# A change to a kernel

A Trainium2 kernel in Tile. Each change is traced through the code before it is run; then its result is given, and at the end why.

## The inputs

From the reference program:

~~~python
D_MODEL = 1024
BATCH = 1
SEQ = 256
DEPTH = 2
CONV_CH = 512
N_HEADS = 8
HEAD_DIM = 64
ATTN_CH = N_HEADS * HEAD_DIM
D_MIX = CONV_CH + ATTN_CH
D_IN = 2 * CONV_CH + 3 * ATTN_CH
CONV_K = 31
GRID_W = 64
WIN_R = 8
WIN_C = 16
Q_CB = 16
N_CB = GRID_W // Q_CB
BAND_C = Q_CB + WIN_C
D_FF = 2816
N_EXPERTS = 8
TOP_K = 2
D_FF_EXPERT = 3584
MOE_BLK = 128
N_DENSE = (DEPTH + 1) // 2
N_MOE = DEPTH // 2
D_PLE = 256
LN_EPS = 1e-5
DEEPNORM_ALPHA = (2.0 * DEPTH) ** 0.25
DEEPNORM_BETA = (8.0 * DEPTH) ** -0.25
CTX_LEN = 256
ATT_HEADS = 8
ATT_KV_HEADS = 2
ATT_HEAD_DIM = 64
ATT_WIDTH = ATT_HEADS * ATT_HEAD_DIM
KV_WIDTH = ATT_KV_HEADS * ATT_HEAD_DIM
WINDOW = 128
BLOCK = 128
ROPE_BASE = 10000.0
M_HEADS = 4
M_HEAD_DIM = 128
M_WIDTH = M_HEADS * M_HEAD_DIM
CONV_K_2 = 5
CHUNK = 128
N_DIR = 2
MIX_WIDTH = ATT_WIDTH + M_WIDTH
EPS = 1e-6
IN_COLS = 2 * ATT_WIDTH + 2 * KV_WIDTH + 5 * M_WIDTH + 2 * N_DIR * M_HEADS
_drawn_inputs = setup_inputs
def setup_inputs(seed=0):
    out = dict(first_inputs(seed))
    for name, value in second_inputs(seed + 1).items():
        if name != "x":
            out[name + "_2"] = value
    return out
def setup_inputs(seed=0):
    import zlib
    import numpy as np
    out = dict(_drawn_inputs(seed))
    spreads = {}
    factors = {'b_in': 4.811,
     'conv_b': 4.771,
     'conv_ln_g': 8.0,
     'conv_ln_b': 8.0,
     'rpb': 8.0,
     'ple_gate_b': 8.0,
     'b_ada_2': 5.401,
     'norm_g_2': 8.0,
     'conv_b_2': 176.654,
     'sink_2': 8.0,
     'head_g_2': 8.0,
     'final_g_2': 23.657}
    for name, (base, spread) in spreads.items():
        noise = np.random.default_rng([zlib.crc32(name.encode()), seed]).standard_normal(out[name].shape)
        drawn = base * np.exp(spread * noise) if base else spread * noise
        out[name] = __import__('jax').numpy.asarray(drawn.astype(out[name].dtype))
    for name, factor in factors.items():
        out[name] = (out[name] * factor).astype(out[name].dtype)
    return out
~~~

## The kernel

This version passes the check below. Parts that the changes do not touch are left out, as marked.

~~~python
import math
from contextlib import ExitStack, contextmanager
import numpy as np
import concourse.bass as bass
import concourse.tile as tile
from concourse import mybir
from concourse.bass import ds
F32 = mybir.dt.float32
F32R = mybir.dt.float32r
BF = mybir.dt.bfloat16
I32 = mybir.dt.int32
AF = mybir.ActivationFunctionType
ALU = mybir.AluOpType
AX = mybir.AxisListType.X
PSUM = bass.MemoryType.PSUM
P = 128
T = 256
D = 1024
DEPTH = 2
ALPHA = (2.0 * DEPTH) ** 0.25
NEG = -1e30
CAPS = [256, 128, 128, 128, 128, 64, 64, 64]
FF = 2816
FE = 3584
NE = 8
# ... lines 26 to 84 left out
        packs.append(np.concatenate(cols, axis=1))
# ... lines 86 to 100 left out
COL_AT = {}
def _columns(inp):
    parts, off = [], 0
    def add(name, v):
        nonlocal off
        parts.append(v)
        COL_AT[name] = off
        off += v.shape[1]
    def vec(name, v):
        add(name, np.ascontiguousarray(np.asarray(v).reshape(-1, P).T))
# ... lines 111 to 132 left out
class Kern:
    def __init__(self, ctx, tc, A, out, dump=None, upto=None):
        self.ctx, self.tc, self.nc, self.A, self.out = ctx, tc, tc.nc, A, out
        self.dump = dump or (lambda *a: None)
        self.upto = upto
        e = ctx.enter_context
        self.cst = e(tc.tile_pool(name="cst", bufs=1))
        self.sm = e(tc.tile_pool(name="sm", bufs=4))
        self.ps = e(tc.tile_pool(name="ps", bufs=1, space=PSUM))
    @contextmanager
    def phase(self, name, nraw, nhl, nx, nrow):
        self.nraw, self.nhl, self.nx, self.nrow = nraw, nhl, nx, nrow
        with self.tc.tile_pool(name="wp" + name, bufs=1) as self.wp, self.tc.tile_pool(name="big" + name, bufs=1) as self.big:
            yield
    def bank(self, tag, name):
        bufs = {"a": 4, "b": 2, "c": 2}[tag]
        return self.ps.tile([P, 512], F32, name=name, tag=tag, bufs=bufs)
    def small(self, shape, name, dt=F32):
        return self.sm.tile(shape, dt, name=name, tag=name)
    def C(self, name):
        which, o, n = CONST_AT[name]
        return (self.const2 if which else self.const)[:, o:o + n]
    def col(self, name, k, n=1):
        o = COL_AT[name] + k
        return self.cols[:, o:o + n]
    def wraw(self, src, k, n, rows=None):
        t = self.wp.tile([P, 2048], F32, name="wraw", tag="wraw", bufs=self.nraw)
        v = t[:, :k * n].rearrange("p (k n) -> p k n", n=n)
        self.nc.sync.dma_start(v, src)
        return v
    def wsplit(self, raw, k, n):
        nc = self.nc
        hi = self.wp.tile([P, 2048], F32R, name="whi", tag="whi", bufs=self.nhl)[:, :k * n].rearrange("p (k n) -> p k n", n=n)
        lo = self.wp.tile([P, 2048], F32R, name="wlo", tag="wlo", bufs=self.nhl)[:, :k * n].rearrange("p (k n) -> p k n", n=n)
        step = max(1, 1024 // n)
        for a in range(0, k, step):
            b = min(k, a + step)
            nc.scalar.activation(hi[:, a:b], raw[:, a:b], AF.Copy)
            nc.vector.tensor_sub(lo[:, a:b], raw[:, a:b], hi[:, a:b])
        return hi, lo
    def wload(self, w2d, k0, kn, c0, n):
        src = w2d[k0 * P:(k0 + kn) * P, c0:c0 + n].rearrange("(k p) n -> p k n", p=P)
        raw = self.wraw(src, kn, n)
        return self.wsplit(raw, kn, n)
    def mm3(self, ps, ahi, alo, bhi, blo, start, stop):
        mm = self.nc.tensor.matmul
        mm(ps, ahi, bhi, start=start, stop=False)
        mm(ps, ahi, blo, start=False, stop=False)
        mm(ps, alo, bhi, start=False, stop=stop)
    def split(self, hi, lo, src, hi_engine="act"):
        if hi_engine == "act":
            self.nc.scalar.activation(hi, src, AF.Copy)
        else:
            self.nc.vector.tensor_copy(hi, src)
        self.nc.vector.tensor_sub(lo, src, hi)
    def rsqrt(self, v, n, name, pool=None):
# ... lines 189 to 191 left out
        else:
            y, t = pool.tile([P, n], F32, name=name + "_y"), pool.tile([P, n], F32, name=name + "_t")
        nc.vector.tensor_scalar(t.bitcast(I32), v.bitcast(I32), 1, None, op0=ALU.logical_shift_right)
        nc.vector.tensor_scalar(y.bitcast(I32), t.bitcast(I32), -1.0, float(0x5F3759DF), op0=ALU.mult, op1=ALU.add)
        for _ in range(3):
# ... lines 197 to 200 left out
    def row(self, v, n=1024):
        t = self.big.tile([P, n], F32, name="row", tag=f"row{n}", bufs=self.nrow if n == 1024 else 1)
        self.nc.gpsimd.dma_start(t, bass.AP(tensor=v.tensor, offset=v.offset, ap=[[0, P], [1, n]]))
        return t
    def setup(self):
        nc, A = self.nc, self.A
        self.x_in = self.xp.tile([P, 2, D], F32, name="xin", tag="z", bufs=2)
        for t in range(2):
            nc.sync.dma_start(self.x_in[:, t], A["x"][0, t * P:(t + 1) * P])
        self.const = self.cst.tile(list(CONST.shape), F32, name="const")
        _, o, n = CONST_AT["ident"]
        nc.scalar.dma_start(self.const[:, o:o + n], A["consts"][:, o:o + n])
        self.cols = self.cst.tile(list(A["cols"].shape), F32, name="cols")
        nc.scalar.dma_start(self.cols, A["cols"])
        nc.scalar.dma_start(self.const[:, n:], A["consts"][:, n:])
        self.wr = self.cst.tile([P, 8, 8], F32, name="wr")
        nc.scalar.dma_start(self.wr, A["w_router"][0].rearrange("(k p) e -> p k e", p=P))
        self.ident = self.C("ident")
        self.ones = self.cst.tile([P, P], F32, name="ones")
        nc.vector.memset(self.ones, 1.0)
        self.om = self.cst.tile([P, P], F32, name="om")
        nc.vector.memset(self.om, 1.0 / 512)
        self.identb = self.cst.tile([P, P], BF, name="identb")
        nc.vector.tensor_copy(self.identb, self.ident)
        self.mb = self.cst.tile([P, 2, P], BF, name="mb")
        nc.vector.tensor_copy(self.mb[:, 0], self.C("m_le"))
        nc.vector.tensor_copy(self.mb[:, 1], self.C("m_ge"))
    def ln_hat(self, z, xhat):
        nc = self.nc
        st = self.small([P, 2, 6], "ln_st")
        for s in range(2):
            nc.vector.bn_stats(st[:, s], z[:, s * 512:(s + 1) * 512])
        mv = self.small([P, 2], "ln_mv")
        nc.vector.bn_aggr(mv, st)
        v = self.small([P, 1], "ln_v")
        nc.vector.tensor_scalar(v, mv[:, 1:2], 1e-5, None, op0=ALU.add)
        r = self.rsqrt(v, 1, "ln")
        nc.vector.tensor_scalar(xhat, z, mv[:, 0:1], r, op0=ALU.subtract, op1=ALU.mult)
    def to_T(self, xhat, gcol, bcol, keep=False):
        nc = self.nc
        hi = self.big.tile([P, 8, T], F32R, name="xhi", tag="xhi", bufs=self.nx)
        lo = self.big.tile([P, 8, T], F32R, name="xlo", tag="xlo", bufs=self.nx)
        full = self.keep_pool.tile([P, 8, T], F32, name="xfull") if keep else None
        for j in range(4):
# ... lines 245 to 249 left out
            f = full[:, 2 * j:2 * j + 2] if keep else self.big.tile([P, 2, T], F32, name="xTf", tag="xTf")
# ... lines 251 to 257 left out
    def affine_rows(self, h, g, b):
        nc = self.nc
        gr, br = self.row(g), self.row(b)
        for t in range(2):
            nc.vector.tensor_mul(h[:, t], h[:, t], gr)
            nc.vector.tensor_add(h[:, t], h[:, t], br)
    def wstat(self, ps, hi, lo, xhi, xlo, kk, k, start, stop, cols):
        mm = self.nc.tensor.matmul
        mm(ps, hi[:, kk, cols], xhi[:, k], start=start, stop=False)
        mm(ps, hi[:, kk, cols], xlo[:, k], start=False, stop=False)
        mm(ps, lo[:, kk, cols], xhi[:, k], start=False, stop=stop)
    def gemm_T(self, w2d, c0, n, xhi, xlo, evict, tag="a"):
        for p0 in range(0, n, 256):
            pn = min(256, n - p0)
            hi, lo = self.wload(w2d, 0, 8, c0 + p0, pn)
            pt = self.bank(tag, "gT")
            for bb in range(pn // P):
                ps = pt[:, bb * 256:(bb + 1) * 256]
                for k in range(8):
                    self.wstat(ps, hi, lo, xhi, xlo, k, k, k == 0, k == 7, slice(bb * P, (bb + 1) * P))
                evict(p0 // P + bb, ps)
    def gemm_tok(self, w2d, c0, n, xhi, xlo, evict, tag="a", K=8):
        pts = [self.bank(tag, "gk") for _ in range(2)]
        per = 2048 // n
# ... lines 282 to 292 left out
    def ln_T(self, z, g, b, gname, bname, keep=False, T_=True):
        for t in range(2):
            self.ln_hat(z[:, t], z[:, t])
        r = (None, None, None)
        if T_:
            r = self.to_T(z, lambda k: self.col(gname, k), lambda k: self.col(bname, k), keep)
        self.affine_rows(z, g, b)
        return r
    def first(self):
        nc, A, tc = self.nc, self.A, self.tc
        h = self.x_in
        hi, lo, _ = self.ln_T(h, A["ln_in_g"], A["ln_in_b"], "ln_in_g", "ln_in_b")
        self.dump("h0", h)
        for i in range(DEPTH):
            mhi, mlo = self.mixer(i, hi, lo)
            z = self.xp.tile([P, 2, D], F32, name="z1", tag="z", bufs=2)
# ... lines 309 to 311 left out
            for n in range(2):
                def ev(t, ps, n=n):
                    nc.vector.tensor_add(z[:, t, n * 512:(n + 1) * 512], ps, h[:, t, n * 512:(n + 1) * 512])
                self.gemm_tok(A["w_out"][i], n * 512, 512, mhi, mlo, ev)
            h = z
            with tc.tile_pool(name=f"route{i}", bufs=1) as self.keep_pool:
# ... lines 318 to 320 left out
            z = self.xp.tile([P, 2, D], F32, name="z2", tag="z", bufs=2)
# ... lines 322 to 332 left out
    def mixer(self, i, hi, lo):
        nc, A, tc = self.nc, self.A, self.tc
        w = A["w_in"][i]
        mhi = self.big.tile([P, 8, T], F32R, name="mhi", tag="xhi", bufs=2)
        mlo = self.big.tile([P, 8, T], F32R, name="mlo", tag="xlo", bufs=2)
        with tc.tile_pool(name=f"mix{i}", bufs=1) as mp:
            bias = mp.tile([P, 2, 8, 128], F32, name="bias")
# ... lines 340 to 343 left out
            sig = mp.tile([P, 4, T], F32, name="sig")
            u = mp.tile([P, 4, T + 30], F32, name="u", tag="u")
            nc.gpsimd.memset(u, 0.0)
            q = mp.tile([P, 4, T], F32, name="q")
            k = mp.tile([P, 4, T], F32, name="k")
            vb = mp.tile([P, 4, 512], F32, name="vb")
            vrow = mp.tile([P, 512], F32, name="vrow")
# ... lines 351 to 357 left out
            y = mp.tile([P, 4, T], F32, name="y")
# ... lines 359 to 370 left out
            v = mp.tile([P, 2, 512], F32, name="v", tag="sig")
# ... lines 372 to 382 left out
            sq = mp.tile([P, 4, T], F32, name="sq", tag="u")
# ... lines 384 to 387 left out
            var = mp.tile([P, T], F32, name="var")
# ... lines 389 to 396 left out
            for jp in range(2):
                s = mp.tile([P, 8, 128], F32, name="s", bufs=2)
# ... lines 399 to 414 left out
                nc.vector.tensor_reduce(mx, s, axis=AX, op=ALU.max, negate=True)
                sums = self.small([P, 8], "asum")
                for h in range(8):
                    nc.scalar.activation(s[:, h], s[:, h], AF.Exp, bias=mx[:, h:h + 1], accum_out=sums[:, h:h + 1])
                nc.vector.reciprocal(sums, sums)
                nc.vector.tensor_mul(s, s, sums[:, :, None].to_broadcast([P, 8, 128]))
                pT = mp.tile([P, 8, P], F32, name="pT")
# ... lines 422 to 433 left out
                for b in range(4):
                    src = po[:, b * P:(b + 1) * P].rearrange("p (j r c) -> p r j c", j=2, r=4)
                    dst = lambda tl: tl[:, 4 + b].rearrange("p (r j c) -> p r j c", r=4, j=4)[:, :, jp * 2:jp * 2 + 2]
                    nc.scalar.activation(dst(mhi), src, AF.Copy)
                    nc.vector.tensor_sub(dst(mlo), src, dst(mhi))
# ... lines 439 to 441 left out
    def ple(self, i, hi, lo, h, z):
        nc, A, tc = self.nc, self.A, self.tc
        with tc.tile_pool(name=f"ple{i}", bufs=1) as pp:
            pt_in = pp.tile([P, 2, 256], F32, name="p_in")
# ... lines 446 to 450 left out
            phi = pp.tile([P, 2, T], F32R, name="phi")
            plo = pp.tile([P, 2, T], F32R, name="plo")
            self.split(phi.rearrange("p k t -> p (k t)"), plo.rearrange("p k t -> p (k t)"), pt)
            e = pp.tile([P, 2, D], F32, name="e")
            gb = self.row(A["ple_gate_b"][i])
            for n in range(2):
                sl = slice(n * 512, (n + 1) * 512)
                def ev(t, ps):
                    nc.vector.tensor_add(e[:, t, sl], ps, gb[:, sl])
                    nc.scalar.activation(e[:, t, sl], e[:, t, sl], AF.Sigmoid)
                self.gemm_tok(A["ple_gate_w"][i], n * 512, 512, hi, lo, ev)
                def ev2(t, ps):
                    nc.vector.tensor_mul(e[:, t, sl], ps, e[:, t, sl])
                    nc.vector.scalar_tensor_tensor(z[:, t, sl], h[:, t, sl], ALPHA, e[:, t, sl],
                                                   op0=ALU.mult, op1=ALU.add)
                self.gemm_tok(A["ple_w"][i], n * 512, 512, phi, plo, ev2, K=2)
    def ffn_pass(self, pool, w1, w3, w2, hi, lo, nff, evict):
        nc = self.nc
        acc = [[self.bank("a", "acc") for _ in range(2)] for _ in range(2)]
        nchunk = nff // 256
        prev = None
        def down(c, ghi, glo, b0):
            whi, wlo = self.wsplit(self.wraw(w2(c * 2, 2), 2, 1024), 2, 1024)
            for kk in range(2):
                f = c * 2 + kk
                for t in range(2):
                    for n in range(2):
                        self.mm3(acc[t][n], ghi[:, b0 + kk, t * P:(t + 1) * P], glo[:, b0 + kk, t * P:(t + 1) * P],
                                 whi[:, kk, n * 512:(n + 1) * 512], wlo[:, kk, n * 512:(n + 1) * 512],
                                 start=(f == 0), stop=(f == nff // P - 1))
        for c in range(nchunk):
            ws = [self.wsplit(self.wraw(w(c * 256, 256), 8, 256), 8, 256) for w in (w1, w3)]
            if c % 2 == 0:
                ghi = pool.tile([P, 4, T], F32R, name="ghi", bufs=2)
                glo = pool.tile([P, 4, T], F32R, name="glo", bufs=2)
            for bb in range(2):
                b = c % 2 * 2 + bb
                pt = self.bank("b", "hps")
                for m in range(2):
                    for k in range(8):
                        wh, wl = ws[m]
                        self.wstat(pt[:, m * 256:(m + 1) * 256], wh, wl, hi, lo, k, k, k == 0, k == 7,
                                   slice(bb * P, (bb + 1) * P))
                s = pool.tile([P, T], F32, name="silu", bufs=2)
                nc.scalar.activation(s, pt[:, :256], AF.Silu)
                g = pool.tile([P, T], F32, name="gg", bufs=2)
                nc.vector.tensor_mul(g, s, pt[:, 256:])
                self.split(ghi[:, b], glo[:, b], g)
            if prev is not None:
                down(*prev)
            prev = (c, ghi, glo, c % 2 * 2)
        down(*prev)
        for t in range(2):
            for n in range(2):
                evict(t, n, acc[t][n])
    def ffn(self, hi, lo, z):
        nc, A = self.nc, self.A
        with self.tc.tile_pool(name="ffn", bufs=1) as pool:
            def up(w):
                return lambda c0, n: w[0][:, c0:c0 + n].rearrange("(k p) n -> p k n", p=P)
            def w2(f, kn):
                return A["ffn_w2"][0][f * P:(f + kn) * P].rearrange("(k p) n -> p k n", p=P)
            def ev(t, n, ps):
                sl = slice(n * 512, (n + 1) * 512)
                nc.vector.tensor_add(z[:, t, sl], z[:, t, sl], ps)
            self.ffn_pass(pool, up(A["ffn_w1"]), up(A["ffn_w3"]), w2, hi, lo, FF, ev)
    def router(self, full):
        nc = self.nc
        rt = self.keep_pool
        lg = rt.tile([P, 2, 8], F32, name="lg")
# ... lines 521 to 525 left out
        V = nc.vector
        lt8 = self.C("lt8").rearrange("p (a b) -> p a b", a=8)
        eid = self.C("eid")
        c1 = rt.tile([P, 2, 8, 8], F32, name="c1")
        c2 = rt.tile([P, 2, 8, 8], F32, name="c2")
        rank = rt.tile([P, 2, 8], F32, name="rank")
# ... lines 532 to 538 left out
        sel = rt.tile([P, 2, 8], F32, name="sel")
        V.tensor_scalar(sel, rank, 1.0, None, op0=ALU.is_le)
        pt = self.bank("c", "ppos")
        mm = nc.tensor.matmul
        before = self.C("before")
# ... lines 544 to 548 left out
        place = rt.tile([P, 2, 8], F32, name="place")
        V.scalar_tensor_tensor(place, pt[:, :16].rearrange("p (t e) -> p t e", t=2), 1.0, sel, op0=ALU.add, op1=ALU.mult)
        cnt = rt.tile([P, 8], F32, name="cnt")
        V.tensor_copy(cnt, pt[:, 16:24])
        d1 = rt.tile([P, 8, 8], F32, name="d1")
        d2 = rt.tile([P, 8, 8], F32, name="d2")
# ... lines 555 to 559 left out
        at = rt.tile([P, 8], F32, name="at")
        V.tensor_reduce(at, d1, axis=AX, op=ALU.add)
        oh = rt.tile([P, 8, 8], F32, name="oh")
        V.tensor_tensor(oh, at[:, None, :].to_broadcast([P, 8, 8]), eid[:, :, None].to_broadcast([P, 8, 8]), op=ALU.is_equal)
        V.tensor_mul(d1, oh, eid[:, None, :].to_broadcast([P, 8, 8]))
        ordf = rt.tile([P, 8], F32, name="ordf")
        V.tensor_reduce(ordf, d1, axis=AX, op=ALU.add)
        ordi = rt.tile([P, 8], I32, name="ordi")
# ... lines 568 to 570 left out
        cs = rt.tile([P, 8], F32, name="cs")
        V.tensor_reduce(cs, d2, axis=AX, op=ALU.add)
        V.tensor_sub(cs, cs, self.C("caps"))
        ovf = rt.tile([P, 1], F32, name="ovf")
        V.tensor_reduce(ovf, cs, axis=AX, op=ALU.max)
        V.tensor_scalar(ovf, ovf, 0.0, None, op0=ALU.max)
        self.ovi = self.cst.tile([P, 1], I32, name="ovi")
        V.tensor_copy(self.ovi, ovf)
        v1 = rt.tile([P, 2], F32, name="v1")
        V.tensor_reduce(v1, lg, axis=AX, op=ALU.max)
        m1 = rt.tile([P, 2, 8], F32, name="m1")
        m2 = rt.tile([P, 2, 8], F32, name="m2")
        V.tensor_scalar(m1, rank, 0.0, None, op0=ALU.is_equal)
        V.tensor_scalar(m2, rank, 1.0, None, op0=ALU.is_equal)
        lm = rt.tile([P, 2, 8], F32, name="lm")
        V.tensor_mul(lm, lg, m2)
        v2 = rt.tile([P, 2], F32, name="v2")
# ... lines 588 to 596 left out
        self.place = self.cst.tile([P, 2, 8], F32, name="places")
        self.gate = self.cst.tile([P, 2, 8], F32, name="gates")
# ... lines 599 to 606 left out
    def moe(self, _, h, z):
        nc, A, tc = self.nc, self.A, self.tc
        self.h, self.z = h, z
        with tc.tile_pool(name="moe", bufs=1) as mp:
            self.mp = mp
            for p in range(8):
                self.expert(p, 0, CAPS[p])
            ov = nc.values_load(self.ovi[0:1, 0:1], min_val=0, max_val=256)
            with tc.If(ov > 0):
                for p in (1, 2, 5, 6):
                    self.expert(p, CAPS[p], 128)
    def w_up(self, name, p, c0, n, k0=0, kn=8):
        w = self.A[name][0]
        return w[ds(self.ex[p], 1), k0 * P:(k0 + kn) * P, c0:c0 + n].rearrange("o (k p) n -> p (o k) n", p=P)
    def w_down(self, p, f, kn):
        return self.A["moe_w2"][0][ds(self.ex[p], 1), f * P:(f + kn) * P].rearrange("o (k p) n -> p (o k) n", p=P)
    def gather(self, p, s0, cap):
        nc, mp = self.nc, self.mp
        wide = max(cap, P)
        oh = mp.tile([P, 2, 256], F32, name="oh", bufs=2)[:, :, :wide]
        iota = self.C("iota2") if cap == 64 else self.C("iota")[:, s0:s0 + cap]
        for t in range(2):
            nc.vector.tensor_scalar(oh[:, t], iota, self.place[:, t, p:p + 1], None, op0=ALU.is_equal)
        if cap == 64:
            xs = mp.tile([P, 8, 64], F32, name="xs", bufs=2)
        else:
            xh = self.big.tile([P, 8, T], F32R, name="xeh", tag="xhi", bufs=2)[:, :, :cap]
            xl = self.big.tile([P, 8, T], F32R, name="xel", tag="xlo", bufs=2)[:, :, :cap]
        per = 512 // cap
        for j in range(8 // per):
            pt = self.bank("c", "pg")
            for jj in range(per):
                k = j * per + jj
                for t in range(2):
                    nc.tensor.matmul(pt[:, jj * cap:(jj + 1) * cap], self.h[:, t, k * P:(k + 1) * P], oh[:, t, :cap],
                                     start=(t == 0), stop=(t == 1))
            v = pt.rearrange("p (k s) -> p k s", s=cap)
            sl = slice(j * per, (j + 1) * per)
            if cap == 64:
                nc.scalar.activation(xs[:, sl], v, AF.Copy)
            else:
                nc.scalar.activation(xh[:, sl], v, AF.Copy)
                nc.vector.tensor_sub(xl[:, sl], v, xh[:, sl])
        ohT = mp.tile([P, 2, T], F32, name="ohT", bufs=2)
        gs = mp.tile([P, 2], F32, name="gs", bufs=2)
        pt = self.bank("c", "pgT")
        for s in range(wide // P):
            for t in range(2):
                nc.tensor.transpose(pt[:, s * 256 + t * P:s * 256 + (t + 1) * P], oh[:, t, s * P:(s + 1) * P], self.ident)
        nc.scalar.activation(ohT[:, :wide // P], pt[:, :wide * 2].rearrange("p (s t) -> p s t", t=T), AF.Copy)
        pt = self.bank("c", "pgs")
        for s in range(wide // P):
            for t in range(2):
                nc.tensor.matmul(pt[:, s:s + 1], oh[:, t, s * P:(s + 1) * P], self.gate[:, t, p:p + 1], start=(t == 0), stop=(t == 1))
        nc.vector.tensor_copy(gs[:, :wide // P], pt[:, :wide // P])
        return ((xs,) if cap == 64 else (xh, xl)), ohT, gs
    def add_z(self, t, n, ps):
        sl = slice(n * 512, (n + 1) * 512)
        self.nc.vector.tensor_add(self.z[:, t, sl], self.z[:, t, sl], ps)
    def expert(self, p, s0, cap):
        nc, mp = self.nc, self.mp
        x, ohT, gs = self.gather(p, s0, cap)
        mm = nc.tensor.matmul
        if cap == 256:
            yg = [mp.tile([P, D], F32, name="yg", tag="ygs", bufs=2) for _ in range(2)]
            def ev(s, n, ps):
                nc.scalar.activation(yg[s][:, n * 512:(n + 1) * 512], ps, AF.Copy, scale=gs[:, s:s + 1])
            self.ffn_pass(mp, lambda c0, n: self.w_up("moe_w1", p, c0, n), lambda c0, n: self.w_up("moe_w3", p, c0, n),
                          lambda f, kn: self.w_down(p, f, kn), x[0], x[1], FE, ev)
            for t in range(2):
                for n in range(2):
                    pt = self.bank("c", "pz")
                    for s in range(2):
                        mm(pt, ohT[:, s, t * P:(t + 1) * P], yg[s][:, n * 512:(n + 1) * 512], start=(s == 0), stop=(s == 1))
                    self.add_z(t, n, pt)
            return
        small = cap == 64
        ys = [self.bank("b", "y") for _ in range(1 if small else 2)]
        prev = None
        nchunk = FE // 512
        def down(c, g):
            pt = self.bank("c", "ptg")
            if small:
                for b in range(4):
                    nc.tensor.transpose(pt[:, b * 64:(b + 1) * 64], g[64:, b * P:(b + 1) * P], self.ident[64:, 64:])
                gT = mp.tile([P, 4, 64], F32, name="gT", bufs=2)
                nc.scalar.activation(gT, pt[:, :256].rearrange("p (b s) -> p b s", b=4), AF.Copy)
            else:
                for b in range(4):
                    nc.tensor.transpose(pt[:, b * P:(b + 1) * P], g[:, b * P:(b + 1) * P], self.ident)
                ghi = mp.tile([P, 4, P], F32R, name="eghi", tag="ghi", bufs=2)
                glo = mp.tile([P, 4, P], F32R, name="eglo", tag="glo", bufs=2)
                self.split(ghi.rearrange("p a b -> p (a b)"), glo.rearrange("p a b -> p (a b)"), pt)
            for k0 in (0, 2):
                raw = self.wraw(self.w_down(p, c * 4 + k0, 2), 2, 1024)
                if not small:
                    whi, wlo = self.wsplit(raw, 2, 1024)
                for kk in range(2):
                    f = c * 4 + k0 + kk
                    st, sp = f == 0, f == FE // P - 1
                    for n in range(2):
                        cs = slice(n * 512, (n + 1) * 512)
                        if small:
                            mm(ys[0][n * 64:(n + 1) * 64], gT[:, k0 + kk], raw[:, kk, cs], start=st, stop=sp)
                        else:
                            self.mm3(ys[n], ghi[:, k0 + kk], glo[:, k0 + kk], whi[:, kk, cs], wlo[:, kk, cs], st, sp)
        for c in range(nchunk):
            g = mp.tile([P, 512], F32, name="eg", bufs=2)
            s = mp.tile([P, 512], F32, name="es", bufs=2)
            if small:
                pt = self.bank("a", "h13")
                for kh in range(2):
                    ws = [self.wraw(self.w_up(w, p, c * 512, 512, kh * 4, 4), 4, 512) for w in ("moe_w1", "moe_w3")]
                    for kk in range(4):
                        k = kh * 4 + kk
# ... lines 722 to 725 left out
            else:
                hs = []
                for w in ("moe_w1", "moe_w3"):
                    pt = self.bank("a", "h")
                    hs.append(pt)
                    for kh in range(2):
                        raw = self.wraw(self.w_up(w, p, c * 512, 512, kh * 4, 4), 4, 512)
                        whi, wlo = self.wsplit(raw, 4, 512)
                        for kk in range(4):
                            k = kh * 4 + kk
                            self.mm3(pt, x[0][:, k], x[1][:, k], whi[:, kk], wlo[:, kk], k == 0, k == 7)
                nc.scalar.activation(s, hs[0], AF.Silu)
                nc.vector.tensor_mul(g, s, hs[1])
            if prev is not None:
                down(*prev)
            prev = (c, g)
        down(*prev)
        yg = mp.tile([P, 2, 512], F32, name="ygs", tag="ygs", bufs=2)
        if small:
            nc.scalar.activation(yg[:, 0], ys[0], AF.Copy, scale=gs[:, 0:1])
        else:
            for n in range(2):
                nc.scalar.activation(yg[:, n], ys[n], AF.Copy, scale=gs[:, 0:1])
        for t in range(2):
            for n in range(2):
                pt = self.bank("c", "pz")
                if small:
                    mm(pt, ohT[n * 64:(n + 1) * 64, 0, t * P:(t + 1) * P], yg[n * 64:(n + 1) * 64, 0], start=True, stop=True)
                else:
                    mm(pt, ohT[:, 0, t * P:(t + 1) * P], yg[:, n], start=True, stop=True)
                self.add_z(t, n, pt)
    def second_setup(self):
        nc, A = self.nc, self.A
        self.const2 = self.c2.tile(list(CONST2.shape), F32, name="const2")
        nc.scalar.dma_start(self.const2, A["consts2"])
        self.mp_ = self.c2.tile([P, 2, P], BF, name="mpos")
        nc.vector.tensor_scalar(self.mp_, self.mb, -1.0, None, op0=ALU.mult)
        self.sinkr = self.c2.tile([P, 2, 8], F32, name="sinkr")
        v = A["sink_2"]
        nc.scalar.dma_start(self.sinkr, bass.AP(tensor=v.tensor, offset=v.offset, ap=[[0, P], [8, 2], [1, 8]]))
    def ada(self, l):
        nc, A = self.nc, self.A
        if l == 0:
            self.scp = self.c2.tile([P, 8, 32], F32, name="scp")
# ... lines 770 to 773 left out
        mods = self.c2.tile([P, 2, 24], F32, name=f"mods{l}")
        for ch in range(6):
# ... lines 776 to 782 left out
            row = self.big.tile([P, 512], F32, name="adarow", tag="adarow")
# ... lines 784 to 793 left out
    def rms_hat(self, x, out):
        nc = self.nc
        ss = self.small([P, 2], "rss")
        for t in range(2):
            nc.scalar.activation(out[:, t], x[:, t], AF.Square, accum_out=ss[:, t:t + 1])
        nc.vector.tensor_scalar(ss, ss, 1.0 / D, 1e-6, op0=ALU.mult, op1=ALU.add)
        r = self.rsqrt(ss, 2, "rms")
        for t in range(2):
            nc.vector.tensor_scalar(out[:, t], x[:, t], r[:, t:t + 1], None, op0=ALU.mult)
    def att_weights(self, l, c0, half):
# ... lines 804 to 806 left out
        t = self.wp.tile([P, 2048], F32, name="wraw", tag="wraw", bufs=self.nraw)
# ... lines 808 to 810 left out
        hi = self.wp.tile([P, 2048], F32R, name="whi", tag="whi", bufs=self.nhl)
        lo = self.wp.tile([P, 2048], F32R, name="wlo", tag="wlo", bufs=self.nhl)
# ... lines 813 to 816 left out
        return hi.rearrange("p (k n) -> p k n", k=8), lo.rearrange("p (k n) -> p k n", k=8)
    def gemm_att(self, l, c0, xhi, xlo, evict):
        for half in range(2):
            hi, lo = self.att_weights(l, c0, half)
            pt = self.bank("a", "gA")
            for g2 in range(2):
                ps = pt[:, g2 * 256:(g2 + 1) * 256]
                for k in range(8):
                    self.wstat(ps, hi, lo, xhi, xlo, k, k, k == 0, k == 7, slice(g2 * P, (g2 + 1) * P))
                evict(half * 2 + g2, ps)
    def hybrid(self, l, s, xt, pool, full):
        nc, A, V, S = self.nc, self.A, self.nc.vector, self.nc.scalar
        w = A["w_in_2"][l]
        mods = self.mods[l]
        xh = self.big.tile([P, 2 * D], F32, name="xh2", tag="z", bufs=2).rearrange("p (t d) -> p t d", t=2)
        self.rms_hat(xt, xh)
        hi, lo, _ = self.to_T(xh, lambda k: mods[:, s, 8 + k:9 + k], lambda k: mods[:, s, k:k + 1])
        nm = "xc"[s]
        wgr = pool.tile([P, 8, 16], F32, name="wgr")
        nc.gpsimd.dma_start(wgr, w[:, 3840:3856].rearrange("(k p) n -> p k n", p=P))
        wg = [self.wp.tile([P, 2048], F32R, name=n, tag=n, bufs=self.nhl)[:, :1024].rearrange("p (k n) -> p k n", k=8)
# ... lines 838 to 849 left out
        ir = pool.tile([36, T], F32, name="ir")
        fr = pool.tile([36, T], F32, name="fr")
# ... lines 852 to 854 left out
        qk = pool.tile([P, 8, T], F32, name="qk")
        def ev_qk(b, ps):
            up = pool.tile([P, T + 4], F32, name="up", bufs=2)
            nc.gpsimd.memset(up[:, 0:2], 0.0)
            nc.gpsimd.memset(up[:, T + 2:], 0.0)
            S.activation(up[:, 2:2 + T], ps, AF.Copy)
            cw = lambda j: self.col(f"conv_w_2{l}", b * 5 + j)
            V.tensor_scalar(qk[:, b], up[:, 0:T], cw(0), None, op0=ALU.mult)
            for j in range(1, 5):
                V.scalar_tensor_tensor(qk[:, b], up[:, j:j + T], cw(j), qk[:, b], op0=ALU.mult, op1=ALU.add)
            S.activation(qk[:, b], qk[:, b], AF.Silu, bias=self.col(f"conv_b_2{l}", b))
        self.gemm_T(w, 1280, 1024, hi, lo, ev_qk)
        ve = pool.tile([P, 2, 4, 129], F32, name="ve")
# ... lines 868 to 870 left out
        kT = self.keys[l, s] = self.c2.tile([P, T], F32, name=f"kT{l}{s}") if s else pool.tile([P, T], F32, name="kT")
        vt = self.vals[l, s] = self.c2.tile([P, 2, P], F32, name=f"vt{l}{s}") if s else pool.tile([P, 2, P], F32, name="vt")
        vT = pool.tile([P, T], F32, name="vT")
        def rope(dst, src, cos, sin):
            pr = self.bank("c", "prope")
            nc.tensor.matmul(pr[:, :T], self.C("perm"), src, start=True, stop=True)
            t2 = pool.tile([P, T], F32, name="rt2")
            V.tensor_mul(t2, pr[:, :T], self.C(sin))
            V.tensor_mul(dst, src, self.C(cos))
            V.tensor_add(dst, dst, t2)
        def ev_kv(b, ps):
# ... lines 882 to 889 left out
            else:
                kr = pool.tile([P, T], F32, name="qraw", bufs=2)
# ... lines 892 to 894 left out
        if full:
            qT = pool.tile([P, 4, T], F32, name="qT")
            def ev_q(g, ps):
                if s:
                    V.tensor_scalar(qT[:, g], ps, 0.125, None, op0=ALU.mult)
                else:
                    qr = pool.tile([P, T], F32, name="qraw", bufs=2)
                    S.activation(qr, ps, AF.Copy)
                    rope(qT[:, g], qr, "cosq", "sinq")
            self.gemm_att(l, 0, hi, lo, ev_q)
            az = pool.tile([P, 4, T], F32, name="az")
            self.gemm_att(l, 768, hi, lo, lambda g, ps: S.activation(az[:, g], ps, AF.Silu))
            so = pool.tile([P, 2, 512], F32, name="so")
            self.gemm_tok(w, 2816, 512, hi, lo, lambda t, ps: S.activation(so[:, t], ps, AF.Sigmoid))
            sz = pool.tile([P, 2, 512], F32, name="sz")
            hgr = self.row(A["head_g_2"][l], 512)
            def ev_z(t, ps):
                S.activation(sz[:, t], ps, AF.Silu)
                V.tensor_mul(sz[:, t], sz[:, t], hgr)
# ... lines 914 to 917 left out
        mhi = self.big.tile([P, 8, T], F32R, name="mhi2", tag="xhi", bufs=self.nx)
        mlo = self.big.tile([P, 8, T], F32R, name="mlo2", tag="xlo", bufs=self.nx)
# ... lines 920 to 926 left out
        gr = self.big.tile([P, D], F32, name="gater", tag="row1024", bufs=self.nrow)
        for hh in range(2):
            pgb = self.bank("c", "pgb")
            for kk in range(4):
                k = hh * 4 + kk
                dg = self.sm.tile([P, P], F32, name="dg", bufs=2)
# ... lines 933 to 936 left out
        for n in range(2):
            pts = [self.bank("a", "po2") for _ in range(2)]
            for part in (1, 0):
                t_ = self.wp.tile([P, 2048], F32, name="wraw", tag="wraw", bufs=self.nraw)
# ... lines 941 to 955 left out
            for t in range(2):
                sl = slice(n * 512, (n + 1) * 512)
                tmp = pool.tile([P, 512], F32, name="otmp", tag="p512", bufs=3)
# ... lines 959 to 961 left out
    def gate_rows(self, pool, ir, fr, l, s):
        nc, V, S = self.nc, self.nc.vector, self.nc.scalar
        rw = lambda n: pool.tile([36, T], F32, name="r_" + n)
# ... lines 965 to 968 left out
        mc = pool.tile([36, 3], F32, name="r_mc")
        dl = pool.tile([36, 2], F32, name="r_dl")
# ... lines 971 to 978 left out
        def vw(t, d, c):
            r = slice(32 * d, 32 * d + 4)
            v = t[r, c * P:(c + 1) * P]
            return v[:, ::-1] if d else v
# ... lines 983 to 998 left out
        if s == 1:
            mf = self.mfin[l] = self.c2.tile([36, 1], F32, name=f"mfin{l}")
# ... lines 1001 to 1011 left out
        cols = pool.tile([P, 8, 36], F32, name="gcols")
        V.tensor_copy(cols, pc[:, :288].rearrange("p (q n) -> p q n", q=8))
        kd = 0 if s == 0 else 1
        dg = pool.tile([36, 36], F32, name="dg36")
# ... lines 1016 to 1018 left out
        dec = pool.tile([P, 36], F32, name="dec")
        V.tensor_copy(dec, pd[:, :36])
        return M, cols, dec
    def mlstm(self, pool, qk, ve, st, l, s, full):
# ... lines 1023 to 1027 left out
        if s:
            Ct = self.Ct[l] = self.c2.tile([P, 8, 129], F32, name=f"Ct{l}")
# ... lines 1030 to 1032 left out
        hs = pool.tile([P, 2, 4, P], F32, name="hs") if full else None
        ST, kt = {}, {}
        for c in range(2):
# ... lines 1036 to 1043 left out
            kt[c] = pool.tile([P, 4, P], F32, name="kt", bufs=2)
            S.activation(kt[c], pk.rearrange("p (h d) -> p h d", h=4), AF.Copy, scale=ks)
        for k in range(2):
            for d in range(2):
# ... lines 1048 to 1050 left out
                if full:
# ... lines 1052 to 1055 left out
                    AT = pool.tile([P, 512], F32, name="AT", tag="p512", bufs=3).rearrange("p (h t) -> p h t", h=4)
# ... lines 1057 to 1059 left out
                    for hp in range(2):
# ... lines 1061 to 1064 left out
                        if inter:
# ... lines 1066 to 1069 left out
                            ie = pool.tile([P, 2, 129], F32, name="ie", bufs=2)
# ... lines 1071 to 1088 left out
                for hp in range(2):
                    pc = self.bank("c", "pC")
                    for j in range(2):
                        h = hp * 2 + j
                        kw = pool.tile([P, P], F32, name="kw", bufs=2)
# ... lines 1094 to 1103 left out
    def mpost(self, pool, hs, so, sz, mhi, mlo):
        nc, V, S = self.nc, self.nc.vector, self.nc.scalar
        hm = hs.rearrange("p c h d -> p c (h d)")
        jk = pool.tile([P, P], F32, name="jk")
        ss = pool.tile([P, 8], F32, name="mss")
# ... lines 1109 to 1123 left out
    def attend(self, pool, l, qT, srcs, window, az, mhi, mlo):
# ... lines 1125 to 1127 left out
        W = nk * 256
        for n in range(2):
            qs = slice(n * P, (n + 1) * P)
            po = self.bank("b", "po3")
            for gh in range(2):
                pT = self.big.tile([P, 2 * D], F32, name="pT2", tag="z", bufs=2)[:, :4 * W].rearrange(
                    "p (k v g q) -> p k v g q", k=2 * nk, v=2, g=2)
                for g2 in range(2):
                    for kv in range(2):
# ... lines 1137 to 1149 left out
                        p = pool.tile([P, 512], F32, name="prob", tag="p512", bufs=3)[:, :W]
# ... lines 1151 to 1168 left out
            at = pool.tile([P, 512], F32, name="att", tag="p512", bufs=3).rearrange("p (g q) -> p g q", g=4)
            V.tensor_mul(at, po.rearrange("p (g q) -> p g q", g=4), az[:, :, qs])
            self.split(mhi[:, :4, qs], mlo[:, :4, qs], at)
    def second(self, x):
        nc, A, tc, V = self.nc, self.A, self.tc, self.nc.vector
# ... lines 1174 to 1178 left out
        ctx = self.xp.tile([P, 2, D], F32, name="ctxt", tag="z", bufs=2)
        for t in range(2):
            nc.scalar.dma_start(ctx[:, t], A["ctx_2"][0, t * P:(t + 1) * P])
        for l in range(2):
            with tc.tile_pool(name=f"ctx{l}", bufs=1) as pool:
# ... lines 1184 to 1186 left out
        for l in range(2):
            with tc.tile_pool(name=f"lat{l}", bufs=1) as pool:
                self.hybrid(l, 0, x, pool, True)
            self.dump(f"x{l}", x)
        xo = self.big.tile([P, 2 * D], F32, name="xo", tag="z", bufs=2).rearrange("p (t d) -> p t d", t=2)
# ... lines 1192 to 1196 left out
def build(ctx, tc, A, out, dump=None, upto=None):
    K = Kern(ctx, tc, A, out, dump, upto)
    K.xp = ctx.enter_context(tc.tile_pool(name="xp", bufs=1))
    K.setup()
    with K.phase("1", 4, 3, 2, 2):
        h = K.first()
    if upto:
        return K
    with tc.tile_pool(name="c2", bufs=1) as K.c2, K.phase("2", 3, 2, 1, 1):
        K.second(h)
    return K
def build_second(ctx, tc, A, out, dump=None, upto=None):
    K = Kern(ctx, tc, A, out, dump, upto)
    K.xp = ctx.enter_context(tc.tile_pool(name="xp", bufs=1))
    K.setup()
    x = K.xp.tile([P, 2, D], F32, name="xs", tag="z", bufs=2)
    for t in range(2):
        tc.nc.scalar.dma_start(x[:, t], A["xin"][t * P:(t + 1) * P])
    with tc.tile_pool(name="c2", bufs=1) as K.c2, K.phase("2", 3, 2, 1, 1):
        K.second(x)
    return K
_DIRECT = ["x", "p", "ln_in_g", "ln_in_b", "w_in", "b_in", "w_out", "b_out", "ln1_g", "ln1_b", "ffn_w1", "ffn_w3", "ffn_w2",
           "w_router", "moe_w1", "moe_w3", "moe_w2", "ple_w", "ple_gate_w", "ple_gate_b", "ln2_g", "ln2_b", "ctx_2",
           "w_ada_2", "w_in_2", "sink_2", "head_g_2", "w_out_2", "final_g_2"]
def _layout(inputs):
    arrays = {n: np.ascontiguousarray(inputs[n]) for n in _DIRECT}
    dr, dc = _rpb_index()
    g = np.asarray(inputs["rpb"])[:, :, dr, dc]
    arrays["rpbg"] = np.ascontiguousarray(g.transpose(0, 2, 3, 1, 4, 5).reshape(DEPTH, P, 2, 8, P))
    arrays["cols"] = _columns(inputs)
    arrays["consts"] = CONST
    arrays["consts2"] = CONST2
    return arrays
def kernel(**inputs):
# ... lines 1231 to 1233 left out
    arrays, A = {}, {}
    for name, a in _layout(inputs).items():
        arrays[f"in_{name}"] = a
        A[name] = nc.dram_tensor(f"in_{name}", a.shape, mybir.dt.from_np(a.dtype), kind="ExternalInput").ap()
    out = nc.dram_tensor("out_0", (1, T, D), F32, kind="ExternalOutput").ap()
# ... lines 1239 to 1243 left out
~~~

## The check

Each version is built for the chip and then run in the instruction-level simulator with its race detector on. The run must end, and the outputs must be finite and agree with the reference within bounds. A version can fail by a data race, a semaphore race, a deadlock, NaN or inf, wrong values, a read of memory that it has not written, or a refusal by the build. The simulator fills memory that was never written with NaN and refuses most reads of bytes that still belong to an earlier tile. Tile gives a tile its slot at its first write; tiles of one tag take their slots in the order in which the code first writes them, while other ready work may be reordered; a deadlock over slots is found when the kernel is built.

## Change 1, to the kernel above

~~~diff
--- before.py
+++ after.py
@@ -469,22 +469,20 @@
         acc = [[self.bank("a", "acc") for _ in range(2)] for _ in range(2)]
         nchunk = nff // 256
         prev = None
-        def down(c, ghi, glo, b0):
+        def down(c, ghi, glo):
             whi, wlo = self.wsplit(self.wraw(w2(c * 2, 2), 2, 1024), 2, 1024)
             for kk in range(2):
                 f = c * 2 + kk
                 for t in range(2):
                     for n in range(2):
-                        self.mm3(acc[t][n], ghi[:, b0 + kk, t * P:(t + 1) * P], glo[:, b0 + kk, t * P:(t + 1) * P],
+                        self.mm3(acc[t][n], ghi[:, kk, t * P:(t + 1) * P], glo[:, kk, t * P:(t + 1) * P],
                                  whi[:, kk, n * 512:(n + 1) * 512], wlo[:, kk, n * 512:(n + 1) * 512],
                                  start=(f == 0), stop=(f == nff // P - 1))
         for c in range(nchunk):
             ws = [self.wsplit(self.wraw(w(c * 256, 256), 8, 256), 8, 256) for w in (w1, w3)]
-            if c % 2 == 0:
-                ghi = pool.tile([P, 4, T], F32R, name="ghi", bufs=2)
-                glo = pool.tile([P, 4, T], F32R, name="glo", bufs=2)
+            ghi = pool.tile([P, 2, T], F32R, name="ghi", bufs=2)
+            glo = pool.tile([P, 2, T], F32R, name="glo", bufs=2)
             for bb in range(2):
-                b = c % 2 * 2 + bb
                 pt = self.bank("b", "hps")
                 for m in range(2):
                     for k in range(8):
@@ -495,10 +493,11 @@
                 nc.scalar.activation(s, pt[:, :256], AF.Silu)
                 g = pool.tile([P, T], F32, name="gg", bufs=2)
                 nc.vector.tensor_mul(g, s, pt[:, 256:])
-                self.split(ghi[:, b], glo[:, b], g)
+                self.split(ghi[:, bb], glo[:, bb], g)
             if prev is not None:
                 down(*prev)
-            prev = (c, ghi, glo, c % 2 * 2)
+            prev = (c, ghi, glo)
+            yield
         down(*prev)
         for t in range(2):
             for n in range(2):
@@ -513,7 +512,8 @@
             def ev(t, n, ps):
                 sl = slice(n * 512, (n + 1) * 512)
                 nc.vector.tensor_add(z[:, t, sl], z[:, t, sl], ps)
-            self.ffn_pass(pool, up(A["ffn_w1"]), up(A["ffn_w3"]), w2, hi, lo, FF, ev)
+            for _ in self.ffn_pass(pool, up(A["ffn_w1"]), up(A["ffn_w3"]), w2, hi, lo, FF, ev):
+                pass
     def router(self, full):
         nc = self.nc
         rt = self.keep_pool
@@ -609,12 +609,40 @@
         self.h, self.z = h, z
         with tc.tile_pool(name="moe", bufs=1) as mp:
             self.mp = mp
-            for p in range(8):
-                self.expert(p, 0, CAPS[p])
+            self.moe_main()
             ov = nc.values_load(self.ovi[0:1, 0:1], min_val=0, max_val=256)
             with tc.If(ov > 0):
                 for p in (1, 2, 5, 6):
-                    self.expert(p, CAPS[p], 128)
+                    for _ in self.expert(p, CAPS[p], 128, self.gather(p, CAPS[p], 128)):
+                        pass
+    def moe_main(self):
+        big = self.expert(0, 0, CAPS[0], self.gather(0, 0, CAPS[0]))
+        small = [p for p in range(8) if CAPS[p] == 64]
+        mid = [p for p in range(8) if CAPS[p] == 128]
+        ready = {p: self.gather(p, 0, 64) for p in small[:2]}
+        n = 0
+        def smalls():
+            for i, p in enumerate(small):
+                for c, _ in enumerate(self.expert(p, 0, 64, ready.pop(p))):
+                    if c == 3 and i + 2 < len(small):
+                        ready[small[i + 2]] = self.gather(small[i + 2], 0, 64)
+                    yield
+        side = smalls()
+        steps_b, steps_s = FE // 256 + 1, (FE // 512 + 1) * len(small)
+        done = 0
+        for i in range(steps_b):
+            next(big, None)
+            while done < (i + 1) * steps_s // steps_b:
+                next(side, None)
+                done += 1
+        for g in (big, side):
+            for _ in g:
+                pass
+        ready = {mid[0]: self.gather(mid[0], 0, 128)}
+        for i, p in enumerate(mid):
+            for c, _ in enumerate(self.expert(p, 0, 128, ready.pop(p))):
+                if c == 4 and i + 1 < len(mid):
+                    ready[mid[i + 1]] = self.gather(mid[i + 1], 0, 128)
     def w_up(self, name, p, c0, n, k0=0, kn=8):
         w = self.A[name][0]
         return w[ds(self.ex[p], 1), k0 * P:(k0 + kn) * P, c0:c0 + n].rearrange("o (k p) n -> p (o k) n", p=P)
@@ -647,8 +675,8 @@
             else:
                 nc.scalar.activation(xh[:, sl], v, AF.Copy)
                 nc.vector.tensor_sub(xl[:, sl], v, xh[:, sl])
-        ohT = mp.tile([P, 2, T], F32, name="ohT", bufs=2)
-        gs = mp.tile([P, 2], F32, name="gs", bufs=2)
+        ohT = mp.tile([P, 2, T], F32, name="ohT", bufs=3)
+        gs = mp.tile([P, 2], F32, name="gs", bufs=4)
         pt = self.bank("c", "pgT")
         for s in range(wide // P):
             for t in range(2):
@@ -663,16 +691,18 @@
     def add_z(self, t, n, ps):
         sl = slice(n * 512, (n + 1) * 512)
         self.nc.vector.tensor_add(self.z[:, t, sl], self.z[:, t, sl], ps)
-    def expert(self, p, s0, cap):
+    def expert(self, p, s0, cap, ready):
         nc, mp = self.nc, self.mp
-        x, ohT, gs = self.gather(p, s0, cap)
+        x, ohT, gs = ready
         mm = nc.tensor.matmul
         if cap == 256:
-            yg = [mp.tile([P, D], F32, name="yg", tag="ygs", bufs=2) for _ in range(2)]
+            yg = []
             def ev(s, n, ps):
+                if n == 0:
+                    yg.append(mp.tile([P, D], F32, name="yg", tag="ygs", bufs=3))
                 nc.scalar.activation(yg[s][:, n * 512:(n + 1) * 512], ps, AF.Copy, scale=gs[:, s:s + 1])
-            self.ffn_pass(mp, lambda c0, n: self.w_up("moe_w1", p, c0, n), lambda c0, n: self.w_up("moe_w3", p, c0, n),
-                          lambda f, kn: self.w_down(p, f, kn), x[0], x[1], FE, ev)
+            yield from self.ffn_pass(mp, lambda c0, n: self.w_up("moe_w1", p, c0, n), lambda c0, n: self.w_up("moe_w3", p, c0, n),
+                                     lambda f, kn: self.w_down(p, f, kn), x[0], x[1], FE, ev)
             for t in range(2):
                 for n in range(2):
                     pt = self.bank("c", "pz")
@@ -714,7 +744,7 @@
             g = mp.tile([P, 512], F32, name="eg", bufs=2)
             s = mp.tile([P, 512], F32, name="es", bufs=2)
             if small:
-                pt = self.bank("a", "h13")
+                pt = self.bank("c", "h13")
                 for kh in range(2):
                     ws = [self.wraw(self.w_up(w, p, c * 512, 512, kh * 4, 4), 4, 512) for w in ("moe_w1", "moe_w3")]
                     for kk in range(4):
@@ -739,8 +769,9 @@
             if prev is not None:
                 down(*prev)
             prev = (c, g)
+            yield
         down(*prev)
-        yg = mp.tile([P, 2, 512], F32, name="ygs", tag="ygs", bufs=2)
+        yg = mp.tile([P, 2, 512], F32, name="ygs", tag="ygs", bufs=3)
         if small:
             nc.scalar.activation(yg[:, 0], ys[0], AF.Copy, scale=gs[:, 0:1])
         else:
~~~

### Trace

1. The hunks in order.
- `ffn_pass`: `ghi`/`glo` shrink from `[P, 4, T]` to `[P, 2, T]`, one pair per chunk, bufs=2; `b0` goes; the function becomes a generator.
- `ffn`: the generator is drained in a loop.
- `moe` / new `moe_main`: expert 0 (256 slots) runs interleaved with the 64-slot experts, then the 128-slot ones run; gathers are issued ahead. Tags touched: `oh`, `xs`, `xhi`/`xlo`, `ohT`, `gs`, PSUM a, b, c.
- `gather`: `ohT` bufs 2 to 3, `gs` bufs 2 to 4. `oh` and `xs` keep bufs=2.
- `expert`: takes `ready`; `yg` is created in `ev`; tag `ygs` goes to bufs=3.
- small `h13` moves from tag a to tag c; a `yield` is added per chunk.

2. `ghi`/`glo`. Chunk c writes `ghi[:, bb]` for bb = 0, 1, then `down(*prev)` reads chunk c-1's tiles at `kk` = 0, 1. Trip 0: tile 0 is written and no down runs. Trip 1: tile 1 is written, down(0) reads tile 0. Trip 2: the first write needs tile 0's slot, whose last reader is down(0), already earlier in the code. Last trip for FE: c = 13, then down(13), f = 26, 27, and `stop` at f == 27. Indices and flags are consistent. The `eghi` tile on the same tag is 4·128 = 512 elements, the same size as 2·256. This closes.

3. Generators. `ffn` drains with `for _ in ...: pass`. The overflow loop calls `self.gather(...)` as an argument, so it is emitted inside the `If`, and then drains. `moe_main` ends the interleave with `for g in (big, side)`, so no tail is lost. `ev` appends to `yg` at n == 0; the evict order is t outer, n inner, so `yg[s]` exists at n = 1. No name is missing.

4. SBUF space. Per partition, `ghi` and `glo` lose 2 KiB in each of four slots, 8 KiB in all. `ohT` gains 2 KiB, `ygs` 4 KiB, `gs` a few bytes. The sum falls, so no space refusal follows.

5. PSUM tags a and b during the interleave. `acc` holds all four a banks, and with `h13` moved off a nothing else asks for one. In b, a small expert holds one bank for `ys` from its first down to its final copy; `hps` tiles pass through the other one, each released by the `Silu` and `tensor_mul`. One free b bank is enough for expert 0 to advance. Distinct tiles sit in distinct banks, so one group's start flag does not clear another's bits (the Trainium skill's PSUM page ties that clearing to a bank and its quadrants).

6. The order of emission in `moe_main`. CAPS = [256,128,128,128,128,64,64,64], so small = [5, 6, 7]. First comes gather(0), as an argument of `self.expert(0, ...)`, then gather(5) and gather(6) from `small[:2]`. Live after these:
- `ohT`: expert 0, 5 and 6, three of three slots.
- `xs`: 5 and 6, two of two slots.
- `gs`: three of four.

7. The step counts: steps_b = 3584//256 + 1 = 15; steps_s = (7 + 1)·3 = 24. At i = 0, 24//15 = 1 side step; at i = 1, 48//15 = 3 in total; at i = 2, 72//15 = 4. The fourth side step resumes expert 5, which emits chunk 3 and yields; `enumerate` gives c = 3. The test `if c == 3 and i + 2 < len(small)` reads 0 + 2 < 3, true, so gather(7) is emitted there, after expert 5's chunk 3 and before its chunks 4, 5 and 6.

8. Is there an `xs` slot for gather(7)? It would be the third tile of a tag with `bufs=2`. `xs` of 5 is expert 5's activation operand `x[0]`. The matmuls in its chunk loop are partly left out (lines 722 to 725), but `for kh`, `for kk`, `k = kh * 4 + kk` around the loaded weights leave `x` as the only gathered operand for `h13`, needed in every chunk through c = 6. `xs` of 6 is needed by expert 6, later still. So gather(7)'s `nc.scalar.activation(xs[:, sl], v, AF.Copy)` has to wait for expert 5's chunk 6. `ready.pop(p)` only drops a Python reference; it moves no reader.

9. What does the waiting copy hold? For cap 64, per = 512 // 64 = 8, so one `pg` bank on tag c carries all eight blocks. Its matmuls can run (`oh` has a slot, since the earlier `oh` tiles end inside their own gathers). The bank stays taken until the stalled copy reads it. One of two c banks is pinned.

10. Could chunks 4 to 6 advance on the other c bank? By itself one bank could suffice: `h13` is released after its product, then `ptg` passes through. But the next c tile in code order is gather(7)'s `pgT`. It is transposed into the second bank and released by the write to `ohT`. That would be the fourth `ohT` tile on bufs=3. The three holders are expert 0 (read at its final `mm(pt, ohT[:, s, ...])`), expert 5 (read at its `pz` matmuls) and expert 6. None has reached its last reader, so this copy stalls too and the second c bank is pinned.

11. Can anything free one of them? Expert 5's chunk 4 needs `self.bank("c", "h13")`, whose first write comes after `pg`, `pgT` and `pgs` of gather(7) on that tag. Tiles of one tag are first written in code order, so no reordering puts it ahead. `pgs` itself already finds no bank. Expert 0 cannot free its `ohT` either: its end needs `pz`, also tag c and later. The cycle is: `h13` of chunk 4 waits for a c bank; the c banks wait for `xs` and `ohT` copies; those wait for readers that follow `h13` of chunks 4 to 6. Here both banks are stuck on every order.

12. Remaining places. The 128-slot chain: gather(mid[i+1]) at c = 4 puts a second pair in `xhi`/`xlo` (bufs=2) while one expert is live, and two `ohT` tiles are alive out of three; it fits. `ygs` with 3 bufs covers expert 0's two tiles plus one small. `h13` on tag c has the same `[P, 512]` F32 shape as on tag a, so its operands stay legal.

13. Weighing. No refusal over shape, operand or space was found, and nothing reads unwritten bytes. The slot cycle at gather(7) does not depend on timing and precedes any simulated value; a slot deadlock is found when the kernel is built. The forecast is a deadlock, with the third `xs` tile against `bufs=2` and the fourth `ohT` against `bufs=3` pinning both c banks.

Verdict before the run: it deadlocks (chance of passing: 4 in 100).

### Result

The version deadlocked.

~~~text
DeadlockException: Deadlock detected!
Tile ctxt_16670 (needed by I-16671, InstDMACopy from kernel.py::1212) is waiting for a slot of tag 'z' of pool 'xp' (bufs=2); all of that tag's slots are held by z1_4256, z2_4661.
Tile oh_8998 (needed by I-8999, InstTensorScalarPtr from kernel.py::657) is waiting for a slot of tag 'oh' (without tag= or offset=, a tile's tag is its name) of pool 'moe' (bufs=2); all of that tag's slots are held by oh_5608, oh_8333.
Tile xs_5611 (needed by I-5629, InstActivation from kernel.py::674) is waiting for a slot of tag 'xs' (without tag= or offset=, a tile's tag is its name) of pool 'moe' (bufs=2); all of that tag's slots are held by xs_4921, xs_4953.
Tile pgs_5636 (needed by I-5637, InstMatmult from kernel.py::688) is waiting for a slot of tag 'c' of pool 'ps' (bufs=2); all of that tag's slots are held by pgT_5632, pg_5612.
Tile ohT_5630 (needed by I-5635, InstActivation from kernel.py::684) is waiting for a slot of tag 'ohT' (without tag= or offset=, a tile's tag is its name) of pool 'moe' (bufs=3); all of that tag's slots are held by ohT_4904, ohT_4940, ohT_4972.
Tile wraw_5836 (needed by I-5837, InstDMACopy from kernel.py::161) is waiting for a slot of tag 'wraw' (without tag= or offset=, a tile's tag is its name) of pool 'wp1' (bufs=4); all of that tag's slots are held by wraw_5803, wraw_5805, wraw_5815, wraw_5817.
If the tiles on a line above must be live at the same time, raise bufs= for their tag or give some of them another tag.
  line 1270, in kernel: with tile.TileContext(nc) as tc, ExitStack() as ctx:
~~~

## Trying a fix

Steps 7 to 11 found it: gather(7), emitted at expert 5's `c == 3`, leaves xs_5611 waiting on xs_4921 and xs_4953, and ohT_5630 on three holders. Thus pg_5612 and pgT_5632 fill both c banks and stop pgs_5636 and `h13`. The gather belongs after expert 5's tail.

~~~diff
--- before.py
+++ after.py
@@ -624,8 +624,8 @@
         def smalls():
             for i, p in enumerate(small):
-                for c, _ in enumerate(self.expert(p, 0, 64, ready.pop(p))):
-                    if c == 3 and i + 2 < len(small):
-                        ready[small[i + 2]] = self.gather(small[i + 2], 0, 64)
+                for _ in self.expert(p, 0, 64, ready.pop(p)):
                     yield
+                if i + 2 < len(small):
+                    ready[small[i + 2]] = self.gather(small[i + 2], 0, 64)
         side = smalls()
         steps_b, steps_s = FE // 256 + 1, (FE // 512 + 1) * len(small)
~~~

After expert 5's tail, its `xs` and `ohT` have their last readers earlier in the code. Gather(7) then brings `xs` to two of two live and `ohT` to three of three, so both c banks pass through, and expert 7 is still gathered before expert 6 runs. No buffer count rises. The remaining risk is a hidden fault in the interleave, such as left-out lines around `h13`; the printed tags b, `ygs` and `xhi` count out, so a pass is likely. Chance of passing: 88 in 100.

The patched version passed the check.

The run confirms that writing gather(7) after expert 5's tail removes the slot cycle, and that no second fault fails this check; it was not run on a chip. The patch cures the fault. It gives up only the placing of gather(7) among expert 5's chunks: expert 7 is still gathered one expert ahead, and the interleave with expert 0 stays. The gather at `c == 4` among the 128-slot experts fits its slots and needs no mending.

## Why change 1 failed

The deciding rule is in the stated check: tiles of one tag are first written in code order, so no later `h13` can take a c bank ahead of the gather's tiles. Before the change, `gather` stood at the head of its own `expert` call, after every reader of the previous expert's tiles. At any point in code order at most one expert's gathered tiles were then live, within `bufs=2`.

On a chip. The build stops while the instructions are being ordered, so no program exists and nothing reaches a chip.

The trace in hindsight. The forecast was right. Steps 8 to 11 decided it, and they hold: a third `xs` against two slots, a fourth `ohT` against three, and both c banks pinned. The step counts of step 7 hold as well. Step 8 leaned on the left-out matmul lines of the small branch for the readers of `x`, and said so; the message's waiting `xs` tile supports it. The patched version keeps the new `bufs` counts, `h13` on tag c and the interleave with expert 0, and it passed. That settles steps 4, 5 and 12 for this check.

To carry over. When a gather is moved ahead of its use, count for each tag it writes the tiles still live where it is written. If every reader that could free a slot of a full tag first needs a later tile of another tag, and all slots of that other tag are held by tiles whose own readers wait for full tags of this kind, the slots form a cycle. Here the other tag was c, held by the gather's own `pg` and `pgT`.
